# A change to a kernel

A Trainium2 kernel in Tile. Each change is traced through the code before it is run; then its result is given, and at the end why.

## The inputs

From the reference program:

~~~python
D_MODEL = 1024
BATCH = 1
SEQ = 256
DEPTH = 2
EPS = 1e-6
D_FF = -(-8 * D_MODEL // (3 * 256)) * 256
POOL_WINDOWS = (2, 4, 8, 16)
POOL_WIDTH = D_MODEL // 2
POOL_GROUP = POOL_WIDTH // len(POOL_WINDOWS)
HGRN_HEADS = 4
HGRN_DK = 128
HGRN_DV = (D_MODEL // 2) // HGRN_HEADS
HGRN_CHUNK = 64
HGRN_KW = HGRN_HEADS * HGRN_DK
HGRN_VW = HGRN_HEADS * HGRN_DV
HYB_IN = POOL_WIDTH + 2 * HGRN_KW + 2 * HGRN_VW
HYB_OUT = POOL_WIDTH + HGRN_VW
DIL_GROUPS = ((128, 1), (512, 4), (2048, 16))
ATT_HEADS_PER_GROUP = 8
ATT_HEAD_DIM = 64
ATT_GROUP_WIDTH = ATT_HEADS_PER_GROUP * ATT_HEAD_DIM
N_ATT_HEADS = len(DIL_GROUPS) * ATT_HEADS_PER_GROUP
ATT_QKV = 3 * len(DIL_GROUPS) * ATT_GROUP_WIDTH
ATT_OUT = ATT_GROUP_WIDTH
REL_BUCKETS = 32
REL_MAX_DIST = 2048
N_HYB = (DEPTH + 1) // 2
N_ATT = DEPTH // 2
D_MIX = D_MODEL
FOX_HEADS = 8
FOX_HEAD_DIM = 64
FOX_WIDTH = FOX_HEADS * FOX_HEAD_DIM
Q_BLOCK = 128
S5_WIDTH = D_MIX - FOX_WIDTH
S5_GROUP = 16
S5_STATE = 64
def setup_inputs(seed=0):
    out = dict(first_inputs(seed))
    for name, value in second_inputs(seed + 1).items():
        if name != "x":
            out[name + "_2"] = value
    return out
def setup_inputs(seed=0):
    import zlib
    import numpy as np
    out = dict(_drawn_inputs(seed))
    spreads = {}
    factors = {'s5_a_re_2': 64.0,
     's5_a_im_2': 33.464,
     's5_log_dt_2': 41.136,
     's5_b_re_2': 40.496,
     's5_b_im_2': 38.424,
     's5_c_re_2': 51.176,
     's5_c_im_2': 43.112,
     's5_b_glu_2': 52.529,
     'mlstm_conv_b_2': 27.375,
     'mlstm_i_bias_2': 36.987,
     'moe_b_group_2': 22.079,
     'moe_b_expert_2': 26.955}
    for name, (base, spread) in spreads.items():
        noise = np.random.default_rng([zlib.crc32(name.encode()), seed]).standard_normal(out[name].shape)
        drawn = base * np.exp(spread * noise) if base else spread * noise
        out[name] = jnp.asarray(drawn.astype(out[name].dtype))
    for name, factor in factors.items():
        out[name] = (out[name] * factor).astype(out[name].dtype)
    return out
~~~

## The kernel

This version passes the check below. Parts that the changes do not touch are left out, as marked.

~~~python
import math
from contextlib import ExitStack
import numpy as np
import concourse.bass as bass
import concourse.tile as tile
from concourse import mybir
F32 = mybir.dt.float32
F32R = mybir.dt.float32r
BF = mybir.dt.bfloat16
U32 = mybir.dt.uint32
I32 = mybir.dt.int32
AF = mybir.ActivationFunctionType
# ... lines 13 to 16 left out
D = 1024
# ... lines 18 to 23 left out
UNIT = 1024
# ... lines 25 to 37 left out
def cols(v):
# ... lines 39 to 95 left out
def pack(inputs):
    I = {k: _f32(v) for k, v in inputs.items()}
# ... lines 98 to 149 left out
    for i, n in enumerate(("re", "im")):
# ... lines 151 to 157 left out
    o["s5_b"] = B.transpose(1, 3, 2, 0, 4).reshape(4, 128, UNIT)
    o["s5_c"] = C.transpose(2, 0, 1, 3)
    o["s5_d"] = cols(I["s5_d_2"][0].reshape(512))
    o["s5_glu"] = form_b(I["s5_w_glu_2"][0])
    o["s5_bg"] = cols(I["s5_b_glu_2"][0])
# ... lines 163 to 184 left out
    m = np.empty((2, 16, 6, 128, UNIT), np.float32)
# ... lines 186 to 190 left out
    o["moe_w"] = m.reshape(32, 6, 128, UNIT)
    o.update(constants())
    return {k: _f32(v) for k, v in o.items()}
class K:
    def __init__(self, tc, a, out, ctx):
        self.tc, self.nc, self.a, self.out = tc, tc.nc, a, out
        nc = self.nc
        E = ctx.enter_context
        self.con = E(tc.tile_pool(name="con", bufs=1))
        self.rawp = E(tc.tile_pool(name="raw", bufs=6))
        self.spl = E(tc.tile_pool(name="spl", bufs=5))
        self.res = E(tc.tile_pool(name="res", bufs=1))
        self.sm = E(tc.tile_pool(name="sm", bufs=2))
        self.tmp = E(tc.tile_pool(name="tmp", bufs=2))
        self.po = E(tc.tile_pool(name="po", bufs=4, space=PSUM))
# ... lines 206 to 215 left out
        self.ident = cm[:, 0:128]
        self.cmask = cm[:, 128:384]
        self.triu = cm[:, 384:640]
        self.onesr = self.con.tile([128, 128], F32R, name="ones")
        self.ones = self.onesr.bitcast(F32)
        one = self.sm.tile([128, 128], F32, tag="adab", name="one")
# ... lines 222 to 225 left out
        self.sel40 = self.con.tile([128, 47], F32, name="sel40")
        nc.vector.memset(self.f40, 0.0)
        nc.gpsimd.memset(self.sel40, 0.0)
        for p in (7, 39):
            nc.gpsimd.memset(self.sel40[:, p:p + 1], 1.0)
        nc.vector.tensor_copy(self.e40, self.f40[:, 0:8])
        for p in (0, 32):
            nc.vector.tensor_copy(self.e40[p:p + 8, :], self.ident[p:p + 8, p:p + 8])
        self.x = [self.res.tile([128, D], F32, name=f"x{t}") for t in range(2)]
# ... lines 235 to 237 left out
        st = ExitStack()
# ... lines 239 to 241 left out
    def nm(self, s):
        self.n += 1
        return f"{s}_{self.n}"
    def raw(self, name, i):
        t = self.rawp.tile([128, UNIT], F32, tag="raw", name=self.nm("raw"))
# ... lines 247 to 264 left out
    AHEAD = 2
    EARLY = 3
    POOLED = (("hyb_out", 1), ("hyb_uv", 2))
    def prepare(self):
        nc = self.nc
        name, i = self.plan.pop(0)
        r = self.raw(name, i)
        pool = self.xtra.get(name, self.spl)
        hi = pool.tile([128, UNIT], F32R, tag="whi", name=self.nm("whi"))
        lo = pool.tile([128, UNIT], F32R, tag="wlo", name=self.nm("wlo"))
        if (name, i) in self.early:
            nc.scalar.copy(hi, r)
            nc.gpsimd.tensor_tensor(lo, r, hi.bitcast(F32), op=ALU.subtract)
        else:
            with self.later():
                nc.scalar.copy(hi, r)
                nc.vector.tensor_tensor(lo, r, hi.bitcast(F32), op=ALU.subtract)
        self.ready.append(((name, i), hi, lo))
    def split(self, name, i):
        while self.plan and len(self.ready) <= self.AHEAD:
            self.prepare()
        key, hi, lo = self.ready.pop(0)
        assert key == (name, i), (key, name, i)
        self.tick()
        return hi, lo
    @staticmethod
# ... lines 291 to 297 stand in the diff
            o = [[("ffn_in", l * 44 + 2 * j), ("ffn_in", l * 44 + 2 * j + 1), ("ffn_out", l * 22 + j - 1)] for j in R(22)]
            return o[0][:2] + sum(o[1:], []) + [("ffn_out", l * 22 + 21)]
        if st == 2:
            return [("att_v", i) for i in R(12)] + [("att_qk", i) for i in R(24)] + [("att_out", i) for i in R(4)]
        if st == 4:
            return ([("ev_u", i) for i in R(4)] + [("ev_v", i) for i in R(4)] + [("ev_qk", i) for i in R(6)]
                    + [("ev_out", i) for i in R(K.EV0)] + [("ev_qk", i) for i in R(6, 8)] + [("ev_out", i) for i in R(K.EV0, K.EV1)] + [("s5_glu", i) for i in R(2)]
                    + [("ev_out", i) for i in R(K.EV1, 8)])
        if st == 6:
            return ([("od_v", i) for i in R(4)] + [("od_qk", i) for i in R(16)] + [("od_v", i) for i in R(4, 8)] + [("od_o", i) for i in R(8)]
                    + [("od_out", i) for i in R(8)])
        return []
    def split_act(self, hi, lo, src, eng=None):
        nc = self.nc
        nc.scalar.copy(hi, src)
        (eng or nc.vector).tensor_tensor(lo, src, hi.bitcast(F32), op=ALU.subtract)
    def psw(self, name="pw"):
        return self.pw.tile([128, 512], F32, tag="w", name=self.nm(name))
    def pso(self, name="po"):
        return self.po.tile([128, 512], F32, tag="o", name=self.nm(name))
    def proj_b(self, act, name, u0, nk, ps, first=False):
        nc = self.nc
        hi, lo = act
        if first:
            ws = [self.split(name, u0 + kk) for kk in range(nk)]
            for t in range(2):
                ts = slice(t * 128, t * 128 + 128)
                for k in range(nk * 2):
                    wh, wl = ws[k // 2]
                    c = slice(k % 2 * 512, k % 2 * 512 + 512)
                    nc.tensor.matmul(ps[t], hi[:, k, ts], wh[:, c], start=(k == 0), stop=False)
                    nc.tensor.matmul(ps[t], hi[:, k, ts], wl[:, c], start=False, stop=False)
                    nc.tensor.matmul(ps[t], lo[:, k, ts], wh[:, c], start=False, stop=(k == nk * 2 - 1))
            return
        for kk in range(nk):
            wh, wl = self.split(name, u0 + kk)
            for k2 in range(2):
                k = kk * 2 + k2
                first = (k == 0)
                last = (k == nk * 2 - 1)
                c = slice(k2 * 512, k2 * 512 + 512)
                for t in range(2):
                    ts = slice(t * 128, t * 128 + 128)
                    nc.tensor.matmul(ps[t], hi[:, k, ts], wh[:, c], start=first, stop=False)
                    nc.tensor.matmul(ps[t], hi[:, k, ts], wl[:, c], start=False, stop=False)
                    nc.tensor.matmul(ps[t], lo[:, k, ts], wh[:, c], start=False, stop=last)
    def proj_a(self, act, name, u, o):
        nc = self.nc
        hi, lo = act
        wh, wl = self.split(name, u)
        for k in range(8):
            c = slice(k * 128, k * 128 + 128)
            nc.tensor.matmul(o, wh[:, c], hi[:, k, :], start=(k == 0), stop=False)
            nc.tensor.matmul(o, wh[:, c], lo[:, k, :], start=False, stop=False)
            nc.tensor.matmul(o, wl[:, c], hi[:, k, :], start=False, stop=(k == 7))
    def proj_a2(self, act, name, u, ps=None):
        if ps is None:
            ps = self.psw("pa")
        for n in range(2):
            self.proj_a(act, name, u + n, ps[:, n * 256:(n + 1) * 256])
        return ps
    def small_w(self, wname):
        nc = self.nc
        w = self.rawp.tile([128, 256], F32, tag="raw", name=self.nm("swr"))
        nc.sync.dma_start(out=w.rearrange("p (k n) -> p k n", k=8), in_=self.a[wname])
        wh = self.spl.tile([128, 256], F32R, tag="whi", name=self.nm("swh"))
        wl = self.spl.tile([128, 256], F32R, tag="wlo", name=self.nm("swl"))
        self.split_act(wh, wl, w)
        return wh, wl
    def small_a(self, act, w, nm_):
        nc = self.nc
        hi, lo = act
        wh, wl = w
        ps = self.psw(nm_)
        o = ps[:32, :256]
        for k in range(8):
            c = slice(k * 32, k * 32 + 32)
            nc.tensor.matmul(o, wh[:, c], hi[:, k, :], start=(k == 0), stop=False)
            nc.tensor.matmul(o, wh[:, c], lo[:, k, :], start=False, stop=False)
            nc.tensor.matmul(o, wl[:, c], hi[:, k, :], start=False, stop=(k == 7))
        return o
    def act_tiles(self):
        hi = self.res.tile([128, 8, 256], F32R, tag="hTh", name=self.nm("hTh"))
        lo = self.res.tile([128, 8, 256], F32R, tag="hTl", name=self.nm("hTl"))
        return hi, lo
    def rows40(self, src):
        V = self.nc.vector
        s = self.sm.tile([40, 128], F32R, tag="s8", name=self.nm("s8"))
        V.tensor_copy(s, src)
        V.tensor_tensor(self.f40[32:40, :], src[32:40, :], s[32:40, :].bitcast(F32), op=ALU.subtract)
        V.tensor_copy(s[32:40, :], self.f40[32:40, :])
        return s
    def first_norm(self, i):
        nc = self.nc
        act = self.act_tiles()
        m = self.mods[i]
        pts, dgs = [], []
        for t in range(2):
            r = self.rms_of(self.halves(self.x[t]))
            dg = self.tmp.tile([128, 128], F32, tag="diag", name=self.nm("diag"))
            nc.vector.tensor_scalar(dg, self.ident, r, None, op0=ALU.mult)
            dgs.append(dg)
        for _ in self.modulation(i, (0,), True):
            pass
        for t in range(2):
            x, dg = self.x[t], dgs[t]
            u = self.tmp.tile([128, D], F32, tag="big", name=self.nm("xa"), bufs=2)
            for q in range(2):
                c = slice(q * 512, q * 512 + 512)
                nc.gpsimd.tensor_tensor(u[:, c], x[:, c], m[1][:, c], op=ALU.mult)
                ps = self.pso("tf")
                pts.append(ps)
                for k in range(4):
                    nc.tensor.matmul(ps[:, k * 128:(k + 1) * 128], u[:, (q * 4 + k) * 128:(q * 4 + k + 1) * 128], dg,
                                     start=(k == 0), stop=False, skip_group_check=True)
        if i == 0:
            self.gate_bounds()
        for _ in range(self.AHEAD + 1):
            self.prepare()
        for t in range(2):
            for q in range(2):
# ... lines 419 to 424 stand in the diff
    def evac_feat(self, act, t, q, ps):
        nc = self.nc
        hi, lo = act
        v = ps.rearrange("p (k t) -> p k t", k=4)
        ks = slice(q * 4, q * 4 + 4)
        ts = slice(t * 128, (t + 1) * 128)
        ai = nc.scalar.copy(hi[:, ks, ts], v)
        vi = nc.vector.tensor_tensor(lo[:, ks, ts], v, hi[:, ks, ts].bitcast(F32), op=ALU.subtract)
        self.tail["act"], self.tail["dve"] = ai, vi
    def feat(self, act, t, src, r, s8):
        nc = self.nc
        if r is not None:
            dg = self.tmp.tile([128, 128], F32, tag="diag", name=self.nm("diag"))
            nc.vector.tensor_scalar(dg, self.ident, r, None, op0=ALU.mult)
        for q in range(2):
            ps = self.psw("tf")
            if r is not None:
                nc.tensor.matmul(ps, s8, self.shift_of(q), start=True, stop=False)
            for kk in range(4):
                k = q * 4 + kk
                o = ps[:, kk * 128:(kk + 1) * 128]
                if r is None:
                    nc.tensor.transpose(o, src[:, k * 128:(k + 1) * 128], self.ident)
                else:
                    nc.tensor.matmul(o, src[:, k * 128:(k + 1) * 128], dg, start=False, stop=(kk == 3))
            self.evac_feat(act, t, q, ps)
    SEED = float(0x5F3759DF - 2 ** 31)
    RS = 1024.0 / 27.0
    def rsqrt(self, v):
        V = self.nc.vector
        n = v.shape[-1]
        t = self.sm.tile([128, n], F32, tag=f"rs_s{n}", name=self.nm("rss"), bufs=4)
        y = self.sm.tile([128, n], F32, tag=f"rs_r{n}", name=self.nm("rsr"), bufs=4)
# ... lines 458 to 466 left out
        V.scalar_tensor_tensor(y, t, 5.0, y, op0=ALU.add, op1=ALU.mult)
# ... lines 468 to 470 left out
    def rstd_of(self, ss, mul, eps):
        n = ss.shape[-1]
        v = self.sm.tile([128, n], F32, tag=f"rs_v{n}", name=self.nm("rsv"), bufs=4)
        self.nc.vector.tensor_scalar(v, ss, self.RS ** 2 * mul, self.RS ** 2 * eps, op0=ALU.mult, op1=ALU.add)
        return self.rsqrt(v)
    SQ = RS / D ** 0.5
    def rms_of(self, halves):
        nc = self.nc
        ss = self.sm.tile([128, 2], F32, tag="ss2", name=self.nm("ss2"), bufs=4)
        sq = self.tmp.tile([128, D], BF, tag="sq", name=self.nm("sq"), bufs=1)
        for n in range(2):
            nc.scalar.activation(sq[:, n * 512:(n + 1) * 512], halves[n], AF.Square, scale=self.SQ,
                                 accum_out=ss[:, n:n + 1])
        v = self.sm.tile([128, 1], F32, tag="rs_v1", name=self.nm("rsv"), bufs=4)
        nc.vector.scalar_tensor_tensor(v, ss[:, 0:1], self.RS ** 2 * EPS, ss[:, 1:2], op0=ALU.add, op1=ALU.add)
        return self.rsqrt(v)
    def halves(self, x):
        return [x[:, 0:512], x[:, 512:1024]]
    def join(self, ps, i, nxt):
        nc = self.nc
        act = self.act_tiles()
        gp = self.mods[i][2]
        for t in range(2):
            x = self.x[t]
            u = self.tmp.tile([128, D], F32, tag="big", name=self.nm("pay"), bufs=2)
            r = self.rms_of(ps[t])
# ... lines 497 to 502 left out
            if nxt:
                s8, ab, _ = self.mods[i + 1]
                r = self.rms_of(self.halves(x))
                for n in range(2):
                    c = slice(n * 512, (n + 1) * 512)
                    self.tail["pool"] = nc.gpsimd.tensor_tensor(u[:, c], x[:, c], ab[:, c], op=ALU.mult)
                self.feat(act, t, u, r, s8)
# ... lines 510 to 513 left out
    def mod_setup(self):
# ... lines 515 to 518 left out
        self.cs = self.con.tile([128, 8], F32, name="cs")
        nc.scalar.activation(self.cs, c, AF.Silu)
    TWO = ((2, 1), (2, 2), (3, 1), (3, 2))
    MIX = {0: (1, 3, 5), 1: (1, 3, 5, 7)}
    def modulation(self, i, blocks=(1, 0, 2), both=False):
        nc = self.nc
        V = nc.vector
        m = self.mods.setdefault(i, [None, None, None])
        for b in blocks:
            mix = both and b in self.MIX
            unit = self.ones if b else self.sel40
            if b:
                tag, src = (("ab", "npre"), ("gp", "npost"))[b - 1]
                g = self.res.tile([128, D], F32, tag=tag, name=self.nm(tag))
                nc.sync.dma_start(out=g, in_=self.a[src][i:i + 1, :].to_broadcast([128, D]))
            bias = self.sm.tile([64, 512], F32, tag="adab", name=self.nm("adab"))
            for n in range(2):
                nc.sync.dma_start(out=bias[32 * n:32 * n + 1, :],
                                  in_=self.a["ada_b"][i:i + 1, b * D + n * 512:b * D + n * 512 + 512])
            acc = (self.res.tile([128, D], F32, tag="yh", name=self.nm("modp")) if both and b == 0 else
                   self.tmp.tile([128, D], F32, tag="modp", name=self.nm("modp"), bufs=1))
            pb = None
            def banks():
                return [self.psw("modb") for _ in range(2 if b else 1)]
            def add(w, col, first, last):
                if b:
                    for n in range(2):
                        nc.tensor.matmul(pb[n], col, w[:, n * 512:n * 512 + 512], start=first, stop=last,
                                         skip_group_check=True)
                else:
                    for c in range(8):
                        nc.tensor.matmul(pb[0][0:40, 0:128], col[:, 7 - c:47 - c], w[:, c * 128:(c + 1) * 128],
                                         start=(first and c == 0), stop=(last and c == 7), skip_group_check=True)
            if mix:
                pb = banks()
                if b == 0:
                    scs = self.tmp.tile([128, 8, 47], F32, tag="sq", name=self.nm("scs"), bufs=1)
                    for k in self.MIX[0]:
                        nc.gpsimd.tensor_scalar(scs[:, k], unit, self.cs[:, k:k + 1], None, op0=ALU.mult)
            for k in range(8):
                w = self.raw("ada_w", i * 24 + b * 8 + k)
                if mix and k in self.MIX[b]:
                    if b:
                        cb = self.tmp.tile([128, 128], F32, tag="diag", name=self.nm("cbc"))
                        nc.gpsimd.tensor_scalar(cb, unit, self.cs[:, k:k + 1], None, op0=ALU.mult)
                    else:
                        cb = scs[:, k]
                    add(w, cb, k == self.MIX[b][0], False)
                elif k:
                    V.scalar_tensor_tensor(acc, w, self.cs[:, k:k + 1], acc, op0=ALU.mult, op1=ALU.add)
# ... lines 569 to 572 left out
                if k in (2, 4):
                    n = k // 2 - 1
                    o = acc[32 * n:32 * n + 1, n * 512:n * 512 + 512]
                    V.tensor_tensor(o, o, bias[32 * n:32 * n + 1, :], op=ALU.add)
                if k < 7:
                    yield
            if not mix:
                pb = banks()
            if b and not mix and (i, b) in self.TWO:
                for n in range(2):
                    c = slice(n * 512, n * 512 + 512)
                    h = self.tmp.tile([128, 512], F32R, tag="sq", name=self.nm("modh"), bufs=1)
                    l = self.sm.tile([128, 512], F32R, tag="adab", name=self.nm("modl"))
                    nc.scalar.copy(h, acc[:, c])
                    V.tensor_tensor(l, acc[:, c], h.bitcast(F32), op=ALU.subtract)
                    nc.tensor.matmul(pb[n], self.onesr, h, start=True, stop=False)
                    nc.tensor.matmul(pb[n], self.onesr, l, start=False, stop=True)
            else:
                add(acc, unit, not mix, True)
            if b == 0:
                m[0] = self.rows40(pb[0][0:40, 0:128])
            else:
                for n in range(2):
                    c = slice(n * 512, n * 512 + 512)
                    if b == 1:
                        V.scalar_tensor_tensor(g[:, c], pb[n], 1.0, g[:, c], op0=ALU.add, op1=ALU.mult)
                    else:
                        V.tensor_tensor(g[:, c], g[:, c], pb[n], op=ALU.mult)
                m[b] = g
            yield
    def ffn(self, act, l, hook=None):
        nc = self.nc
        ps = [[self.pso("fo") for n in range(2)] for t in range(2)]
        with self.tc.tile_pool(name=f"ff{l}", bufs=2) as P, self.tc.tile_pool(name=f"fx{l}", bufs=3) as X:
            def hidden(p):
                hh = P.tile([128, 256], F32R, tag="fhh", name=self.nm("fhh"), bufs=self.HOLD + 1)
                hl = P.tile([128, 256], F32R, tag="fhl", name=self.nm("fhl"), bufs=self.HOLD + 1)
                s = P.tile([128, 256], F32, tag="fs", name=self.nm("fs"))
# ... lines 611 to 623 left out
            for t in range(2):
                ts = slice(t * 128, t * 128 + 128)
                s = P.tile([128, 256], F32, tag="fs", name=self.nm("fs"))
# ... lines 627 to 630 left out
                for j in range(2):
                    o = pt[:, j * 128:j * 128 + 128]
                    nc.tensor.transpose(o, h[:, j * 128:j * 128 + 128], self.ident)
                    self.split_act(hs[j][0][:, ts], hs[j][1][:, ts], o)
            late = []
            for j in range(22):
                if 2 <= j:
                    hs.append(None)
                    p = self.proj_a2(act, "ffn_in", l * 44 + j * 2)
                    self.down(ps, hs[j - 1], "ffn_out", l * 22 + j - 1, False, False, late if j > 22 - self.HOLD else None)
                    hs[j] = hidden(p)
                elif j == 0:
# ... lines 643 to 649 left out
    def down(self, ps, act, name, u, first, last, late=None):
        nc = self.nc
        hh, hl = act
        wh, wl = self.split(name, u)
        def part(t):
            ts = slice(t * 128, t * 128 + 128)
            for n in range(2):
                c = slice(n * 512, n * 512 + 512)
                nc.tensor.matmul(ps[t][n], hh[:, ts], wh[:, c], start=first, stop=False)
                nc.tensor.matmul(ps[t][n], hh[:, ts], wl[:, c], start=False, stop=False)
            for n in range(2):
                c = slice(n * 512, n * 512 + 512)
                nc.tensor.matmul(ps[t][n], hl[:, ts], wh[:, c], start=False, stop=last)
# ... lines 663 to 665 left out
        else:
            late.append(part)
# ... lines 668 to 671 left out
    def acc_tiles(self):
        return [[self.pso("acc") for n in range(2)] for t in range(2)]
    def out_proj(self, ps, yact, name, ks, nk, hold=HOLD):
        yh, yl = yact
        late = []
        for k in ks:
            self.down(ps, (yh[:, k, :], yl[:, k, :]), name, k, k == 0, k == nk - 1,
                      late if k >= nk - hold else None)
        self.run_late(late)
    def y_tiles(self):
        yh = self.res.tile([128, 8, 256], F32R, tag="yh", name=self.nm("yh"))
        yl = self.res.tile([128, 8, 256], F32R, tag="yl", name=self.nm("yl"))
        return yh, yl
    def gate_bounds(self):
        nc = self.nc
        lb0 = self.con.tile([128, 4], F32, name="hlb0")
        nc.sync.dma_start(out=lb0, in_=self.a["hgrn_lb"])
        ghc = self.con.tile([128, 1], F32, name="hgc")
        nc.sync.dma_start(out=ghc, in_=self.a["hgrn_g"])
        lt = self.con.tile([128, 6, 4], F32, name="hlt")
        nc.vector.tensor_tensor(lt[:, 0], lb0, lb0, op=ALU.subtract)
        nc.scalar.activation(lt[:, 1], lt[:, 0], AF.Exp)
        nc.vector.reciprocal(lt[:, 2], lt[:, 1])
        nc.vector.tensor_tensor(lt[:, 3], lt[:, 1], lt[:, 2], op=ALU.mult)
        nc.vector.tensor_tensor(lt[:, 4], lt[:, 3], lt[:, 3], op=ALU.subtract)
        lb = self.con.tile([128, 4], F32, name="hlb")
        nc.vector.tensor_scalar(lb, lt[:, 4], 0.0, None, op0=ALU.max)
        omlb = self.con.tile([128, 4], F32, name="homlb")
        nc.vector.tensor_scalar(omlb, lb, -1.0, 1.0, op0=ALU.mult, op1=ALU.add)
        llb = self.con.tile([128, 4], F32, name="hllb")
        nc.vector.tensor_scalar(lt[:, 0], lb, 2.0 ** -60, None, op0=ALU.max)
        nc.scalar.activation(llb, lt[:, 0], AF.Ln)
        nc.vector.tensor_scalar(lt[:, 1], lb, 0.0, NEG, op0=ALU.is_le, op1=ALU.mult)
        nc.vector.tensor_tensor(llb, llb, lt[:, 1], op=ALU.add)
        lom = self.con.tile([128, 4], F32, name="hlom")
        nc.vector.tensor_scalar(lt[:, 2], omlb, 2.0 ** -60, None, op0=ALU.max)
        nc.scalar.activation(lom, lt[:, 2], AF.Ln)
        self.hg = ghc, omlb, llb, lom
    def hybrid(self, act):
        nc, tc, a = self.nc, self.tc, self.a
        with tc.tile_pool(name="hy", bufs=1) as P:
            yact = self.y_tiles()
            yh, yl = yact
            kT = P.tile([128, 4, 256], F32, name="hkT")
            lfT = P.tile([128, 4, 256], F32, name="hlfT", tag="b4_0")
# ... lines 717 to 723 stand in the diff
                nc.sync.dma_start(out=Mr, in_=a["c_lvl"][:, i0:i1, :])
                nc.vector.tensor_copy(M[:, i0:i1, :], Mr)
            lmask = P.tile([128, 8, 128], F32, name="hlm")
            nc.sync.dma_start(out=lmask, in_=a["c_lmask"])
            ghc, omlb, llb, lom = self.hg
            t1 = P.tile([128, 1024], F32, name="ht", tag="ht")
            b = P.tile([128, 1024], F32, name="htb", tag="hAA")
            t2 = lfT.rearrange("p h t -> p (h t)")
            us = [slice(0, 512), slice(512, 1024)]
            hs = [slice(h * 256, h * 256 + 256) for h in range(4)]
            for u in range(2):
                nc.scalar.activation(t1[:, us[u]], zs[u], AF.Abs)
            nc.scalar.activation(t1, t1, AF.Exp, scale=-1.0)
            nc.scalar.activation(t1, t1, AF.Ln, bias=1.0)
            for u in range(2):
                nc.vector.scalar_tensor_tensor(t2[:, us[u]], zs[u], 0.0, t1[:, us[u]], op0=ALU.min, op1=ALU.subtract)
                nc.vector.tensor_tensor(t1[:, us[u]], t2[:, us[u]], zs[u], op=ALU.subtract)
            nc.scalar.activation(t1, t1, AF.Exp)
            for h, c in enumerate(hs):
                nc.vector.tensor_scalar(kT[:, h, :], t1[:, c], omlb[:, h:h + 1], None, op0=ALU.mult)
            for h, c in enumerate(hs):
                nc.vector.tensor_scalar(b[:, c], t2[:, c], lom[:, h:h + 1], None, op0=ALU.add)
                nc.vector.tensor_scalar(t1[:, c], b[:, c], llb[:, h:h + 1], None, op0=ALU.subtract)
# ... lines 747 to 749 left out
            nc.scalar.activation(t1, t1, AF.Ln, bias=1.0)
            for u in range(2):
                nc.vector.tensor_tensor(t2[:, us[u]], b[:, us[u]], t1[:, us[u]], op=ALU.add)
                for t in range(2):
                    pt = self.psw("hlt")
                    for h in range(2):
                        nc.tensor.transpose(pt[:, h * 128:(h + 1) * 128], lfT[:, u * 2 + h, t * 128:(t + 1) * 128], self.ident)
                    c = slice(u * 256, u * 256 + 256)
                    nc.scalar.copy(lfh[:, t, c], pt[:, 0:256])
                    nc.vector.tensor_tensor(lfl[:, t, c], pt[:, 0:256], lfh[:, t, c].bitcast(F32), op=ALU.subtract)
            for u in range(2):
                p = self.proj_a2(act, "hyb_fq", 4 + 2 * u, self.pso("hq"))
# ... lines 762 to 766 left out
            def levels(t, g, hp):
# ... lines 768 to 780 left out
                for li in range(4):
# ... lines 782 to 796 left out
                    mk = lmask[:, lv - 1:lv, :].to_broadcast([128, 2, 128])
# ... lines 798 to 801 left out
                if g == 1:
# ... lines 803 to 806 left out
                    nc.vector.copy_predicated(A[t][:, hv], lmask[:, 7:8, :].to_broadcast([128, 2, 128]).bitcast(U32),
# ... lines 808 to 814 left out
            nc.scalar.copy(AX_.rearrange("p h t -> p (h t)"), pa)
# ... lines 816 to 819 left out
            pu = [self.pso("hu"), self.pso("hu")]
            self.proj_b(act, "hyb_uv", 0, 4, pu)
            for t in range(2):
                nc.scalar.copy(u_[:, t, :], pu[t])
            v = P.tile([128, 2, 512], F32, name="hv")
            pv = [self.pso("hv"), self.pso("hv")]
            self.proj_b(act, "hyb_uv", 4, 4, pv)
            for t in range(2):
                nc.scalar.copy(v[:, t, :], pv[t])
            pb = P.tile([128, 4, 3, 128], F32, name="hpb")
            nc.sync.dma_start(out=pb, in_=a["c_pool"])
# ... lines 831 to 834 left out
            for g in range(4):
                gs = slice(g * 128, (g + 1) * 128)
                pd = self.psw("hd")
                nc.tensor.matmul(pd[:, 0:256], u_[:, 0, gs], pb[:, g, 0:2, :], start=True, stop=False)
                nc.tensor.matmul(pd[:, 128:256], u_[:, 1, gs], pb[:, g, 2, :], start=False, stop=True)
                d = P.tile([128, 256], F32, tag="hd", name=self.nm("hdd"))
                nc.scalar.copy(d, pd[:, 0:256])
# ... lines 842 to 845 left out
                self.split_act(yh[:, g, :], yl[:, g, :], y)
            sg = P.tile([128, 4, 256], F32, name="hsg", tag="b4_2")
            for u in range(2):
                p = self.proj_a2(act, "hyb_g", 2 * u, self.pso("hg"))
# ... lines 850 to 852 left out
            for t in range(2):
# ... lines 854 to 862 left out
                sq = self.tmp.tile([128, D], BF, tag="sq", name=self.nm("sq"), bufs=1)
                for h in range(4):
                    hs = slice(h * 128, (h + 1) * 128)
                    nc.scalar.activation(sq[:, hs], po[:, hs], AF.Square, accum_out=ssq[:, t, h:h + 1])
                r = self.rstd_of(ssq[:, t, :], 1.0 / 128, EPS)
                pt = self.psw("hot")
                for h in range(4):
                    hs = slice(h * 128, (h + 1) * 128)
                    dg = self.tmp.tile([128, 128], F32, tag="diag", name=self.nm("diag"))
# ... lines 872 to 878 left out
            acc = self.acc_tiles()
# ... lines 880 to 890 left out
        ps = self.psw("arb")
# ... lines 892 to 896 left out
    def dilated(self, act):
        nc, tc, a = self.nc, self.tc, self.a
        with tc.tile_pool(name="at", bufs=1) as P:
            yact = self.y_tiles()
            yh, yl = yact
# ... lines 902 to 909 left out
            bias = {0: load_bias(0)}
# ... lines 911 to 919 left out
            acc = None
            for pr in range(4):
# ... lines 922 to 932 left out
                def weights(hh, t):
                    W = 128 * (t + 1)
# ... lines 935 to 972 left out
                scs = {}
# ... lines 974 to 987 left out
            acc = self.acc_tiles()
# ... lines 989 to 992 left out
        gr = self.res.tile([128, D], F32, tag="gp", name=self.nm("lngr"))
        br = self.res.tile([128, D], F32, tag="ab", name=self.nm("lnbr"))
# ... lines 995 to 1000 left out
    def gate_setup(self, l, norm):
        nc = self.nc
        V = nc.vector
        w = self.sm.tile([128, 8, 32], F32, tag="gwt", name=self.nm("gwt"), bufs=1)
        nc.sync.dma_start(out=w, in_=self.a["moe_gw"][l])
        g = self.sm.tile([128, 2, 20], F32, tag="gsb", name=self.nm("gsb"), bufs=1)
        nc.sync.dma_start(out=g[:, 1], in_=self.a["moe_gb"][l:l + 1, :].to_broadcast([128, 20]))
        if norm:
            c = self.sm.tile([128, 2, 8], F32, tag="gbc", name=self.nm("gbc"), bufs=1)
            nc.sync.dma_start(out=c, in_=self.a["ln_c"][2 * l])
            pb = self.psw("gb")
            wc = self.sm.tile([128, 8, 32], F32, tag="adab", name=self.nm("gwc"))
            s = self.sm.tile([128, 2, 20], F32, tag="s8", name=self.nm("gws"))
# ... lines 1014 to 1021 left out
    def gate_logits(self, lg, t, z, first=None):
# ... lines 1023 to 1041 left out
    def logits(self):
        return self.sm.tile([128, 2, 20], F32, tag="glg", name=self.nm("glg"), bufs=1)
    def ln_gate(self, ps, cols_):
        nc = self.nc
        gr, br = cols_
        V = nc.vector
        lg = self.logits()
        gs = self.gate[1]
        st = []
        for t in range(2):
            x = self.x[t]
            z = self.tmp.tile([128, D], F32, tag="big", name=self.nm("lnz"), bufs=2)
# ... lines 1054 to 1061 left out
            sq = self.tmp.tile([128, D], BF, tag="sq", name=self.nm("sq"), bufs=1)
# ... lines 1063 to 1083 left out
    def operand(self, t, after=None):
# ... lines 1085 to 1108 left out
    def ln(self, ps, cols_, last=False):
        nc = self.nc
        gr, br = cols_
        V = nc.vector
        act = None if last else self.act_tiles()
        halves = [slice(0, 512), slice(512, 1024)]
        st = []
        for t in range(2):
            x = self.x[t]
            z = self.tmp.tile([128, D], F32, tag="big", name=self.nm("lnz"), bufs=2)
# ... lines 1119 to 1125 left out
            sq = self.tmp.tile([128, D], BF, tag="sq", name=self.nm("sq"), bufs=1)
# ... lines 1127 to 1154 left out
    def s5_tables(self, P):
# ... lines 1156 to 1159 left out
        are, aim = pr[:, 0], pr[:, 1]
# ... lines 1161 to 1174 left out
        cs = P.tile([128, 2, 16], F32, name="s5cs")
# ... lines 1176 to 1194 left out
        v.tensor_tensor(den, are, are, op=ALU.mult)
# ... lines 1196 to 1208 left out
        for q in range(4):
            js = slice(q * 4, q * 4 + 4)
            E = P.tile([128, 4, 2, 256], F32, tag="s5E", name=self.nm("s5E"), bufs=2)
# ... lines 1212 to 1239 left out
        c0 = self.rawp.tile([128, 2, 16, 32], F32, tag="raw", name=self.nm("raw"))
# ... lines 1241 to 1253 left out
    def even(self, act):
        nc, tc, a = self.nc, self.tc, self.a
        with tc.tile_pool(name="ev", bufs=1) as P:
            yact = self.y_tiles()
            yh, yl = yact
# ... lines 1259 to 1276 left out
            ncT = self.tmp.tile([40, 384], F32R, tag="sq", name="enc", bufs=1)
# ... lines 1278 to 1288 left out
            def state_space(jj):
                bt = self.rawp.tile([128, 4, 2, 128], F32, tag="raw", name=self.nm("raw"))
# ... lines 1291 to 1293 left out
                    tb = self.rawp.tile([128, 2, 2, 256], F32, tag="raw", name=self.nm("raw"))
# ... lines 1295 to 1297 left out
                for q in range(4):
# ... lines 1299 to 1301 left out
                    pb = self.psw("eb")
# ... lines 1303 to 1305 left out
                    m = self.tmp.tile([128, 2, 2, 256], F32, tag="big", name=self.nm("em"), bufs=2)
# ... lines 1307 to 1328 left out
            kz = [self.sm.tile([128, 2, 256], F32, tag="adab", name=f"ekz{i}") for i in range(2)]
            for z in kz:
                nc.gpsimd.memset(z, 0.0)
            def fox(pr, bank):
# ... lines 1333 to 1339 left out
                for hh in range(2):
# ... lines 1341 to 1347 left out
                    for t in range(2):
                        W = 128 * (t + 1)
# ... lines 1350 to 1377 left out
            v = self.tmp.tile([128, 2, 512], F32, tag="modp", name="ev_", bufs=1)
# ... lines 1379 to 1384 left out
            acc = self.acc_tiles()
# ... lines 1386 to 1390 left out
            wl = [self.split("s5_glu", kk) for kk in range(2)]
            pgs = [self.psw("eg") for _ in range(2)]
            for n in range(4):
                o = pgs[n // 2][:, (n % 2) * 256:(n % 2) * 256 + 256]
                for k in range(4):
                    wh, wlo = wl[k // 2]
# ... lines 1397 to 1421 left out
        nc.scalar.activation(w, w, AF.Ln, bias=1.0)
        nc.vector.scalar_tensor_tensor(lf, z, 0.0, w, op0=ALU.min, op1=ALU.subtract)
        return pt
    def mlstm(self, act):
        nc, tc, a = self.nc, self.tc, self.a
        with tc.tile_pool(name="ml", bufs=1) as P:
            yact = self.y_tiles()
            yh, yl = yact
# ... lines 1430 to 1441 left out
            lfi = self.sm.tile([128, 2, 2, 40], F32, tag="adab", name="mlfi")
# ... lines 1443 to 1453 left out
            fgc = self.tmp.tile([40, 4, 256], F32, tag="modp", name="mfgc", bufs=1)
# ... lines 1455 to 1459 left out
            Gs = self.tmp.tile([40, 256], F32R, tag="sq", name="mGs", bufs=1)
# ... lines 1461 to 1477 left out
                qk = self.sm.tile([128, 2, 256], F32, tag="adab", name=self.nm("mqk"))
# ... lines 1479 to 1486 left out
            def scores(hd):
# ... lines 1488 to 1491 left out
                for t in range(2):
                    W = 128 * (t + 1)
                    ts = slice(t * 128, (t + 1) * 128)
                    cs = slice(128 * t, 128 * t + W)
# ... lines 1496 to 1518 left out
                sy = self.tmp.tile([128, 2, 2, 256], F32, tag="big", name=self.nm("msy"), bufs=2)
# ... lines 1520 to 1530 left out
            acc = self.acc_tiles()
# ... lines 1532 to 1614 left out
    def moe(self, lg, l):
        nc, tc, a = self.nc, self.tc, self.a
        V = nc.vector
        acc = self.acc_tiles()
        with tc.tile_pool(name=f"moe{l}", bufs=1) as P:
# ... lines 1620 to 1720 left out
            def scaled(y, cw):
                yh = P.tile([128, 1024], F32R, tag="yh", name=self.nm("yh"), bufs=1)
                yl = P.tile([128, 1024], F32R, tag="yl", name=self.nm("yl"), bufs=1)
# ... lines 1724 to 1728 left out
            def scatter(oT, ys, first, last):
                yh, yl = ys
# ... lines 1731 to 1736 left out
            def front(b):
# ... lines 1738 to 1743 left out
                cs = T([128, 16])
                V.tensor_tensor_scan(cs, self.ones[:, 0:16], has, 0.0, ALU.mult, ALU.add)
                sel = T([128, 16])
                V.scalar_tensor_tensor(sel, cs, 1.0, has, op0=ALU.is_equal, op1=ALU.mult)
# ... lines 1748 to 1755 left out
                for i in range(6):
                    t = tile_of("raw" if b else "pre" if i < self.MP[l] else "mw")
                    nc.sync.dma_start(out=t, in_=a["moe_w"][bass.ds(e, 1), i].rearrange("o p n -> (o p) n"))
                    w.append(t)
                r1 = T([128, 1])
                V.scalar_tensor_tensor(sc, sel, 1.0, rem, op0=ALU.mult, op1=ALU.mult, accum_out=r1)
                pb = T([128, 2])
                cb = T([128, 2])
                for t in range(2):
                    V.scalar_tensor_tensor(sc, sel, 1.0, pos[:, t, :], op0=ALU.mult, op1=ALU.mult,
                                           accum_out=pb[:, t:t + 1])
                    V.scalar_tensor_tensor(sc, sel, 1.0, comb[:, t, :], op0=ALU.mult, op1=ALU.mult,
                                           accum_out=cb[:, t:t + 1])
                V.scalar_tensor_tensor(pb, r1.to_broadcast([128, 2]), -64.0, pb, op0=ALU.mult, op1=ALU.add)
                V.tensor_tensor(rem, rem, sel, op=ALU.subtract)
                oh = T([128, 2, 2, 64], F32R)
                oc = T([128, 2, 2, 64])
                for t in range(2):
                    V.tensor_tensor(oh[:, t], io[:, None, :].to_broadcast([128, 2, 64]),
                                    pb[:, t:t + 1, None].to_broadcast([128, 2, 64]), op=ALU.is_equal)
                    V.tensor_scalar(oc[:, t], oh[:, t].bitcast(F32), cb[:, t:t + 1], None, op0=ALU.mult)
                xg = tile_of("yh" if b else "raw")
                for n in range(2):
# ... lines 1779 to 1784 left out
                    nc.scalar.copy(xg[:, c], ps)
                own = "" if b else "0"
                xb = tile_of("yl" if b else "mw" if self.MP[l] < self.MW else "pre").rearrange("p (k t) -> p k t", k=8)
                for q in range(2):
                    ps = self.psw("xt")
                    for kk in range(4):
                        k_ = q * 4 + kk
                        nc.tensor.transpose(ps[:, kk * 128:kk * 128 + 128], xg[:, k_ * 128:(k_ + 1) * 128], self.ident)
# ... lines 1793 to 1816 left out
            for p in range(8):
# ... lines 1818 to 1821 left out
                for c0, c1 in parts:
                    G = self.psw("mg")[:, 0:c1 - c0]
                    if ws is None:
                        ws = []
                        for i in range(4):
                            ws.append([get(2 * p + h, i) for h in range(2)])
# ... lines 1828 to 1834 left out
                    Gs.append(G)
# ... lines 1836 to 1846 left out
                for f in range(2):
                    ws.append([get(2 * p + h, 4 + f) for h in range(2)])
# ... lines 1849 to 1856 left out
                if p == 6:
                    first = front(0)
            scatter(*late)
            if l == 0 and self.hi > 6:
                self.plan = self.plan_of(6)
                while len(self.ready) <= self.AHEAD:
                    self.prepare()
            n = nc.values_load(tot[0:1, 0:1], min_val=0, max_val=7)
            def more(b):
                with tc.If(n > b):
                    w, xb, (oT, cw) = first if b == 0 else front(b)
                    rest(w, xb, oT, cw)
                    if b < 6:
                        more(b + 1)
            more(0)
        return acc
    def run(self, lo=0, hi=8):
        nc, tc = self.nc, self.tc
        act = None
        self.plan = [u for st in range(lo, min(hi, 5)) for u in self.plan_of(st)]
        self.xtra = {}
        self.early = {u for st in range(lo, 7) for u in self.plan_of(st)[:self.EARLY]}
        self.early |= {(n, i) for n, d in self.POOLED for i in range(0, 44, d)}
        if lo == 6:
            self.plan = self.plan_of(6)
        self.hi = hi
        def hook(P):
            self.s5_tables(P)
# ... lines 1885 to 1891 stand in the diff
                hook(P)
        late = ExitStack()
        for st in range(lo, hi):
            if st in (4, 6) or st > 4 and st == lo:
                late.close()
                self.pre_pool = late.enter_context(tc.tile_pool(name=f"pre{st}", bufs=1))
                self.pre = []
            if st < 4:
                self.bg.append(self.modulation(st, (2,)))
# ... lines 1901 to 1907 stand in the diff
                elif st == 2:
                    ps = self.dilated(act)
                else:
                    ps = self.ffn(act, st // 2, hook if st == 1 else None)
                self.drain()
                act = self.join(ps, st, st < 3 and st + 1 < hi)
            else:
                if act is None:
                    act = self.raw_logits((st - 5) // 2) if st % 2 else self.raw_feat()
                if st % 2:
                    ps = self.moe(act, (st - 5) // 2)
                    c = self.ln_setup(st - 4)
                else:
                    c = self.ln_setup(st - 4)
                    ps = self.even(act) if st == 4 else self.mlstm(act)
                act = self.ln(ps, c, last=(st == 7)) if st % 2 else self.ln_gate(ps, c)
        late.close()
        if hi < 8:
            for t in range(2):
                nc.sync.dma_start(out=self.out[t * 128:(t + 1) * 128, :], in_=self.x[t])
    def raw_feat(self):
        nc = self.nc
        act = self.act_tiles()
# ... lines 1931 to 1933 left out
def build(tc, aps, out, lo=0, hi=8):
    with ExitStack() as ctx:
        k = K(tc, aps, out, ctx)
        k.dram = ctx.enter_context(tc.tile_pool(name="dr", bufs=1, space=DRAM))
        k.run(lo, hi)
def kernel(**inputs):
# ... lines 1940 to 1945 left out
    out = nc.dram_tensor("out_0", (S, D), F32, kind="ExternalOutput").ap()
# ... lines 1947 to 1949 left out
    return r.results[0]["out_0"].reshape(1, S, D)
~~~

## The check

Each version is built for the chip and then run in the instruction-level simulator with its race detector on. The run must end, and the outputs must be finite and agree with the reference within bounds. A version can fail by a data race, a semaphore race, a deadlock, NaN or inf, wrong values, a read of memory that it has not written, or a refusal by the build. The simulator fills memory that was never written with NaN and refuses most reads of bytes that still belong to an earlier tile. Tile gives a tile its slot at its first write; tiles of one tag take their slots in the order in which the code first writes them, while other ready work may be reordered; a deadlock over slots is found when the kernel is built. The race detector takes semaphore waits and drains, with what follows from them, as order. Queue order serves between TensorE's matmuls and transposes, except in the row-tile case below; on another engine it does not order a compute instruction's write after an earlier compute instruction's read, whatever the distance. It also counts as data races, when nothing orders them, two engines on one PSUM bank and 32-partition quadrant, reads included; two matmuls from different row tiles of one tiling mode into one bank and quadrant; and two Pool instructions in which different Q7 cores both read or both write the same 16 partitions, the cores being counted from each operand's start partition. A wait on an engine's compute instruction covers its earlier compute instructions. Most reads of SBUF or PSUM bytes last written under another tensor's name are refused, padding included.

## Change 1, to the kernel above

~~~diff
--- before.py
+++ after.py
@@ -291,7 +291,7 @@
     def plan_of(st):
         R = range
         if st == 0:
-            return ([("hyb_fq", i) for i in R(8)] + [("hyb_uv", i) for i in R(8)] + [("hyb_g", i) for i in R(4)]
+            return ([("hyb_fq", i) for i in R(4, 8)] + [("hyb_uv", i) for i in R(8)] + [("hyb_g", i) for i in R(4)]
                     + [("hyb_out", i) for i in R(8)])
         if st in (1, 3):
             l = st // 2
@@ -419,6 +419,103 @@
                 ps = pts[t * 2 + q]
                 nc.tensor.matmul(ps, m[0], self.shift_of(q), start=False, stop=True, skip_group_check=True)
                 self.evac_feat(act, t, q, ps)
+        return act
+    MIXH = {1: (1, 3, 5), 0: (1, 3, 5)}
+    def first_half(self):
+        nc = self.nc
+        V = nc.vector
+        act = self.act_tiles()
+        hi, lo = act
+        halves = [slice(0, 512), slice(512, 1024)]
+        g = self.res.tile([128, D], F32, tag="ab", name="ab0")
+        nc.sync.dma_start(out=g, in_=self.a["npre"][0:1, :].to_broadcast([128, D]))
+        bias = []
+        for b in range(2):
+            bias.append(self.sm.tile([64, 512], F32, tag="adab", name=self.nm("adab")))
+            for n, c in enumerate(halves):
+                nc.sync.dma_start(out=bias[b][32 * n:32 * n + 1, :],
+                                  in_=self.a["ada_b"][0:1, b * D + n * 512:b * D + n * 512 + 512])
+        cols = [self.tmp.tile([128, 8, 47], F32, tag="sq", name="scs", bufs=1),
+                self.res.tile([128, 8, 128], F32, tag="yl", name="cbs")]
+        accs = [self.res.tile([128, D], F32, tag="yh", name="modp0"),
+                self.tmp.tile([128, D], F32, tag="modp", name="modp1", bufs=1)]
+        units = [self.sel40, self.ones]
+        for b in (1, 0):
+            for k in self.MIXH[b]:
+                nc.gpsimd.tensor_scalar(cols[b][:, k], units[b], self.cs[:, k:k + 1], None, op0=ALU.mult)
+        dgs = []
+        for t in range(2):
+            r = self.rms_of(self.halves(self.x[t]))
+            dg = self.tmp.tile([128, 128], F32, tag="diag", name=self.nm("diag"))
+            V.tensor_scalar(dg, self.ident, r, None, op0=ALU.mult)
+            dgs.append(dg)
+        us = [self.tmp.tile([128, D], F32, tag="big", name=self.nm("xa"), bufs=2) for t in range(2)]
+        self.zs = [self.pso("hf") for u in range(2)]
+        def pairs(name, u, c):
+            w = self.rawp.tile([128, UNIT], F32, tag="raw", name=self.nm("raw"))
+            nc.sync.dma_start(out=w.rearrange("p (u n) -> p u n", u=2),
+                              in_=self.a[name][u:u + 2, :, c].rearrange("u p n -> p u n"))
+            return w
+        def add(b, pb, w, col, first, last):
+            if b:
+                nc.tensor.matmul(pb, col, w, start=first, stop=last, skip_group_check=True)
+            else:
+                for c in range(4):
+                    nc.tensor.matmul(pb[0:40, 0:128], col[:, 7 - c:47 - c], w[:, c * 128:(c + 1) * 128],
+                                     start=(first and c == 0), stop=(last and c == 3), skip_group_check=True)
+        for q, c in enumerate(halves):
+            pts = []
+            for b in (1, 0):
+                acc = accs[b][:, c]
+                pb = self.psw("modb")
+                n = 0
+                for j in range(4):
+                    w = pairs("ada_w", b * 8 + 2 * j, c)
+                    for i in range(2):
+                        k = 2 * j + i
+                        wk = w[:, halves[i]]
+                        if k in self.MIXH[b]:
+                            add(b, pb, wk, cols[b][:, k], k == self.MIXH[b][0], False)
+                        elif n == 0:
+                            V.tensor_scalar(acc, wk, self.cs[:, k:k + 1], None, op0=ALU.mult)
+                            o = acc[32 * q:32 * q + 1, :]
+                            V.tensor_tensor(o, o, bias[b][32 * q:32 * q + 1, :], op=ALU.add)
+                            n = 1
+                        else:
+                            V.scalar_tensor_tensor(acc, wk, self.cs[:, k:k + 1], acc, op0=ALU.mult, op1=ALU.add)
+                add(b, pb, acc, units[b], not self.MIXH[b], True)
+                if b:
+                    V.scalar_tensor_tensor(g[:, c], pb, 1.0, g[:, c], op0=ALU.add, op1=ALU.mult)
+                    for t in range(2):
+                        nc.gpsimd.tensor_tensor(us[t][:, c], self.x[t][:, c], g[:, c], op=ALU.mult)
+                        ps = self.psw("tf")
+                        pts.append(ps)
+                        for k in range(4):
+                            nc.tensor.matmul(ps[:, k * 128:(k + 1) * 128], us[t][:, (q * 4 + k) * 128:(q * 4 + k + 1) * 128],
+                                             dgs[t], start=(k == 0), stop=False, skip_group_check=True)
+                else:
+                    s8 = self.rows40(pb[0:40, 0:128])
+            fs = [pairs("hyb_fq", 2 * u, c) for u in range(2)]
+            if q:
+                self.gate_bounds()
+                for _ in range(self.AHEAD):
+                    self.prepare()
+            for t in range(2):
+                nc.tensor.matmul(pts[t], s8, self.shift_of(0), start=False, stop=True, skip_group_check=True)
+                self.evac_feat(act, t, q, pts[t])
+            for u in range(2):
+                wh = self.spl.tile([128, UNIT], F32R, tag="whi", name=self.nm("whi"))
+                wl = self.spl.tile([128, UNIT], F32R, tag="wlo", name=self.nm("wlo"))
+                nc.scalar.copy(wh, fs[u])
+                (V if q or u else nc.gpsimd).tensor_tensor(wl, fs[u], wh.bitcast(F32), op=ALU.subtract)
+                for n in range(2):
+                    o = self.zs[u][:, n * 256:n * 256 + 256]
+                    for kk in range(4):
+                        k = q * 4 + kk
+                        wc = slice(n * 512 + kk * 128, n * 512 + kk * 128 + 128)
+                        nc.tensor.matmul(o, wh[:, wc], hi[:, k, :], start=(k == 0), stop=False, skip_group_check=True)
+                        nc.tensor.matmul(o, wh[:, wc], lo[:, k, :], start=False, stop=False, skip_group_check=True)
+                        nc.tensor.matmul(o, wl[:, wc], hi[:, k, :], start=False, stop=(k == 7), skip_group_check=True)
         return act
     def shift_of(self, q):
         return self.e40[:, q * 4:q * 4 + 4, None].to_broadcast([40, 4, 128])
@@ -717,7 +814,7 @@
             qT = P.tile([128, 4, 256], F32, name="hqT")
             lfh = P.tile([128, 2, 512], F32R, name="hlfh", tag="b4_1")
             lfl = P.tile([128, 2, 512], F32R, name="hlfl", tag="b4_2")
-            zs = [self.proj_a2(act, "hyb_fq", 2 * u, self.pso("hf")) for u in range(2)]
+            zs = self.zs
             M = P.tile([128, 9, 128], F32R, name="hM")
             for i0, i1 in ((0, 8), (8, 9)):
                 Mr = self.rawp.tile([128, i1 - i0, 128], F32, tag="raw", name=self.nm("raw"))
@@ -1885,7 +1982,7 @@
             self.att_bias(P)
         if lo < 4:
             self.mod_setup()
-            for _ in self.modulation(lo, (1,), True):
+            for _ in () if lo == 0 else self.modulation(lo, (1,), True):
                 pass
         if 1 < lo < 5:
             with tc.tile_pool(name="s5t", bufs=2) as P:
@@ -1901,7 +1998,7 @@
                 if st < 3 and st + 1 < hi:
                     self.bg.append(self.modulation(st + 1, (1, 0)))
                 if act is None:
-                    act = self.first_norm(st)
+                    act = self.first_norm(st) if st else self.first_half()
                 self.every = self.EVERY[st]
                 if st == 0:
                     ps = self.hybrid(act)
~~~

### Trace

1. The hunks in order.
 - `plan_of(0)`: `hyb_fq` shrinks from `R(8)` to `R(4, 8)`. It touches the plan, the `early` set and the order of `raw`, `whi` and `wlo` tiles.
 - New `first_half`: tiles in `res` ("ab", "yl", "yh"), `sm` ("adab"), `tmp` ("sq", "diag", "big", "modp"), `rawp` ("raw"), `spl` ("whi", "wlo"), PSUM tag "w" (`modb`, `tf`) and tag "o" (`self.zs`).
 - `hybrid`: `zs = self.zs` replaces two `proj_a2` calls.
 - `run`: `modulation(lo, (1,), True)` is skipped when `lo == 0`.
 - `run`: stage 0 calls `first_half`, not `first_norm`.

2. Plan. Units 0 to 3 of `hyb_fq` are now loaded by `pairs("hyb_fq", 2 * u, c)` for u = 0, 1. `hybrid` next calls `proj_a2(act, "hyb_fq", 4 + 2 * u, ...)`, and the plan's first key is ("hyb_fq", 4). `assert key == (name, i)` holds.

3. Index check of `pairs`. For b=1, j=3 it reads units 14 and 15 of `ada_w`, half c, into `w` as two runs of 512. `wk = w[:, halves[i]]` takes k = 6 or 7. This agrees with the old index `i * 24 + b * 8 + k` at i=0. For `hyb_fq`, `wc = n*512 + kk*128` takes unit n, chunk kk of the half, so k = q*4+kk. Correct.

4. Does the shift land in the right rows? `sel40` has ones at columns 7 and 39; `col[:, 7 - c:47 - c]` puts them at c and 32+c. With c = 0..3 the rows are 0..3 and 32..35, and rows 4..7 receive zeros. `shift_of(0)` selects `e40[:, 0:4]` for both halves, which matches a fresh `s8` per half. `start` is set only at c == 0, on one 128-column region that every matmul of the group covers whole. This closes.

5. Bias. k=0 is not in `MIXH`, so `n == 0` there; `acc[32q]` gets `bias[b][32q]`, once per half. Both operands start on partition 32q. Both "adab" tiles live through q=1, and the tag has 2 slots with no other printed use inside the function. Closed.

6. Does `self.zs` accumulate over the two halves? Bank `zs[0]` holds n=0 in columns 0:256 and n=1 in 256:512. At q=0, n=0 runs k=0..3 with `start=(k == 0)`. Then n=1, k=0 again has start set. The Trainium skill's PSUM page states that such a matmul clears the written bits of the whole 2 KiB bank on the quadrants written. So n=0's bits go clear while its partial sum stays. At q=1, n=0, k=4, `start` is False: the bit is clear, so the matmul overwrites the sum of k=0..3. The old `proj_a2` finished all eight k of n=0 before n=1 started. `skip_group_check=True` removes the group check's objection, not the effect. The first 256 columns of each `zs[u]` would be wrong: heads 0 and 2 lose half of their contraction. This is a finding of wrong values, if the kernel gets to run.

7. The "sq" tag of `tmp`, bufs=1. Who writes it, in what order? `cols[0]` is `self.tmp.tile([128, 8, 47], F32, tag="sq", name="scs", bufs=1)`. Its first write is in `for b in (1, 0): for k in self.MIXH[b]: nc.gpsimd.tensor_scalar(cols[b][:, k], ...)`, k = 1, 3, 5 at b=0. After that comes `r = self.rms_of(...)`, whose `sq = self.tmp.tile([128, D], BF, tag="sq", ..., bufs=1)` is written by the Square activations. So `scs` takes the only slot, and `sq` waits until `scs` has had its last read.

8. When is the last read of `scs`? `add(b, pb, wk, cols[b][:, k], ...)` with b=0 runs in both halves: at q=0 for k = 1, 3, 5 and at q=1 for k = 1, 3, 5. The release waits on the q=1, b=0, k=5 matmuls.

9. Can those matmuls run without `sq`? The "w" tag's first writes in code order are: q0 `modb` b=1, q0 `tf` t=0, q0 `tf` t=1, q0 `modb` b=0, q1 `modb` b=1, q1 `tf` twice, q1 `modb` b=0. The first write to q0 `tf` t=0 is the matmul of `us[0]` with `dgs[0]`. `dgs[0]` is `V.tensor_scalar(dg, self.ident, r, ...)`, and r comes from `rms_of`'s `accum_out`, the same instruction that writes `sq`.

10. The chain, then: `sq` needs the slot of `scs`; `scs` is freed by q1 `modb` b=0's matmuls; that bank is first written only after q0 `tf` t=0, since tiles of one tag are first written in code order; q0 `tf` t=0 needs `dgs[0]`; `dgs[0]` needs `sq`. The cycle is closed. Even the q=0 read of `scs` is already caught, because q0 `modb` b=0 stands behind both `tf` tiles.

11. Could a spare slot open it? The number of "w" slots is in a left-out line, but the cycle rests on write order, not on that count. "sq" has `bufs=1` in both calls. In `first_norm` both `rms_of` calls came before `modulation(i, (0,), True)` wrote its `scs`, so `sq` was freed first. Reordering of ready work does not help: the Square activations are not ready without a slot.

12. Remaining places. "big": two `us` tiles, two slots. "diag": two `dgs`, two slots. "whi": two at q=0, two prepared, two at q=1; the sixth reuses the first, freed by q=0's matmuls, five slots. "raw": `fs` and prepared tiles come in code order, six slots. The skipped `modulation` made "ab", which `first_half` now makes; `mods[0]` is created by the queued `modulation(st, (2,))` through `setdefault`. Pool's operands, among them `us`, `self.x`, `g` and `cols`, are all SBUF. None of these closes a cycle.

13. Ranking. Step 6 would give wrong values in a run. Steps 7 to 10 come first: the slot cycle is certain on every schedule, and such a deadlock is found when the kernel is built. The forecast is a deadlock over the single "sq" slot.

Verdict before the run: it deadlocks (chance of passing: 2 in 100).

### Result

The version deadlocked.

~~~text
DeadlockException: Deadlock detected!
Tile sq_6_126 (needed by I-127, InstActivation from kernel.py::579) is waiting for a slot of tag 'sq' of pool 'tmp' (bufs=1); all of that tag's slots are held by scs_115.
Tile raw_44_308 (needed by I-309, InstDMACopy from kernel.py::456) is waiting for a slot of tag 'raw' of pool 'raw' (bufs=6); all of that tag's slots are held by raw_29_194, raw_30_202, raw_31_209, raw_41_295, raw_42_300, raw_43_304.
Tile ab_182_1102 (needed by I-1103, InstDMACopy from kernel.py::630) is waiting for a slot of tag 'ab' of pool 'res' (bufs=1); all of that tag's slots are held by ab0_107.
Tile adab_183_1104 (needed by I-1105, InstDMACopy from kernel.py::633) is waiting for a slot of tag 'adab' of pool 'sm' (bufs=2); all of that tag's slots are held by adab_3_109, adab_81_571.
Tile gp_332_1757 (needed by I-1758, InstDMACopy from kernel.py::630) is waiting for a slot of tag 'gp' of pool 'res' (bufs=1); all of that tag's slots are held by gp_80_569.
Tile gwt_2322_11606 (needed by I-11607, InstDMACopy from kernel.py::1102) is waiting for a slot of tag 'gwt' of pool 'sm' (bufs=1); all of that tag's slots are held by gwt_1446_8091.
Tile gsb_2323_11608 (needed by I-11609, InstDMACopy from kernel.py::1104) is waiting for a slot of tag 'gsb' of pool 'sm' (bufs=1); all of that tag's slots are held by gsb_1447_8093.
Tile gbc_2324_11610 (needed by I-11611, InstDMACopy from kernel.py::1107) is waiting for a slot of tag 'gbc' of pool 'sm' (bufs=1); all of that tag's slots are held by gbc_1448_8095.
If the tiles on a line above must be live at the same time, raise bufs= for their tag or give some of them another tag.
  line 2044, in kernel: with tile.TileContext(nc) as tc:
~~~

## Trying a fix

Steps 7 to 10 found this: sq_6_126, the first rms_of tile, waits for the single "sq" slot that scs_115 holds. The repair writes scs after both Square tiles. Step 6's second start in each zs bank, hidden by the deadlock, is mended too.

~~~diff
--- before.py
+++ after.py
@@ -441,7 +441,4 @@
                 self.tmp.tile([128, D], F32, tag="modp", name="modp1", bufs=1)]
         units = [self.sel40, self.ones]
-        for b in (1, 0):
-            for k in self.MIXH[b]:
-                nc.gpsimd.tensor_scalar(cols[b][:, k], units[b], self.cs[:, k:k + 1], None, op0=ALU.mult)
         dgs = []
         for t in range(2):
@@ -450,4 +447,7 @@
             V.tensor_scalar(dg, self.ident, r, None, op0=ALU.mult)
             dgs.append(dg)
+        for b in (1, 0):
+            for k in self.MIXH[b]:
+                nc.gpsimd.tensor_scalar(cols[b][:, k], units[b], self.cs[:, k:k + 1], None, op0=ALU.mult)
         us = [self.tmp.tile([128, D], F32, tag="big", name=self.nm("xa"), bufs=2) for t in range(2)]
         self.zs = [self.pso("hf") for u in range(2)]
@@ -514,5 +514,5 @@
                         k = q * 4 + kk
                         wc = slice(n * 512 + kk * 128, n * 512 + kk * 128 + 128)
-                        nc.tensor.matmul(o, wh[:, wc], hi[:, k, :], start=(k == 0), stop=False, skip_group_check=True)
+                        nc.tensor.matmul(o, wh[:, wc], hi[:, k, :], start=(k == 0 and n == 0), stop=False, skip_group_check=True)
                         nc.tensor.matmul(o, wh[:, wc], lo[:, k, :], start=False, stop=False, skip_group_check=True)
                         nc.tensor.matmul(o, wl[:, wc], hi[:, k, :], start=False, stop=(k == 7), skip_group_check=True)
~~~

Both Square tiles now take and free the "sq" slot before scs takes it, so dgs no longer depends on scs. Each zs bank gets one start, at k=0 of n=0; n=1 then overwrites clear bits, and the second half adds. No tile or space is added. The remaining risks are a further slot cycle, since the count of "w" slots is in a left-out line, and an order of the n=0 and n=1 matmuls other than the code's. Chance of passing: 83 in 100.

The patched version passed the check.

The run confirms that the build ends and that the values agree in the simulator; the patched version was not run on a chip. It does not prove either repair alone. The patch cures the fault and keeps `MIXH` and the whole of `first_half`. It gives up writing `scs` before the Square activations, which now finish first. Another place to mend is the tag: `scs` under one of its own, if space allows.

## Why change 1 failed

A tile takes its slot at its first write, and with `bufs=1` the next tile of the tag waits for the last use of the one before. Before the change, `first_norm` ran both `rms_of` calls before `modulation(i, (0,), True)` wrote its `scs`, which kept these lines safe.

The third hunk rests on the rule of the Trainium skill's PSUM page: a matmul with `start` clears the written bits of its whole bank on the quadrants it writes, so where two sums are open at once in one bank and quadrant, only the first matmul issued there may carry it.

On a chip. The build stops while the instructions are being ordered, so no program exists and nothing reaches a chip.

The trace in hindsight. Steps 7 to 10 decided it, and they hold.

Step 11 met the left-out "w" slot count and rightly did not rest on it, since the first-write order, together with the dependence of the `tf` matmuls on `dgs`, closes the loop whatever that count is.

Step 6 named a second fault, which the build's stop kept from any run. The patched version does not have it: `start=(k == 0 and n == 0)` starts each bank once. It passed with both repairs, and no run had the first repair alone, so the wrong values were never observed.

To carry over. When a change moves work around tiles that share the slots of a tag, list their first writes in code order and check that the last use of the tile whose slot is awaited does not depend, through data or the first-write order of another tag, on the tile that waits. For sums that are open at once in one PSUM bank and quadrant, check that none but the first matmul issued there carries `start`.
